# A change to a kernel

A Trainium2 kernel in raw Bass. Each change is traced through the code before it is run; then its result is given, and at the end why.

## The inputs

From the reference program:

~~~python
D_MODEL = 2048
BATCH = 1
SEQ = 256
DEPTH = 1
MEM_LEN = 256
EPS = 1e-6
ROPE_THETA = 10000.0
MLA_HEADS = 8
MLA_Q_RANK = 512
MLA_KV_RANK = 256
MLA_NOPE = 128
MLA_ROPE = 64
MLA_V = 128
ATTN_Q_BLOCK = 128
MOBA_HEADS = 8
MOBA_HEAD_DIM = 128
MOBA_BLOCK = 256
MOBA_TOPK = 3
MOBA_Q_CHUNK = 16
CROSS_HEADS = 4
CROSS_HEAD_DIM = D_MODEL // CROSS_HEADS
PEER_HEADS = 8
PEER_NKEYS = 128
PEER_N_EXPERTS = PEER_NKEYS * PEER_NKEYS
PEER_DKEY = 256
PEER_TOPK = 16
PEER_TOKEN_CHUNK = 128
MLA_OUT = MLA_HEADS * MLA_V
MOBA_WIDTH = MOBA_HEADS * MOBA_HEAD_DIM
MIX_WIDTH = MLA_OUT + MOBA_WIDTH
IN_COLS = MLA_Q_RANK + MLA_KV_RANK + MLA_ROPE + 3 * MOBA_WIDTH
IN_SPLITS = (MLA_Q_RANK,
             MLA_Q_RANK + MLA_KV_RANK,
             MLA_Q_RANK + MLA_KV_RANK + MLA_ROPE,
             MLA_Q_RANK + MLA_KV_RANK + MLA_ROPE + MOBA_WIDTH,
             MLA_Q_RANK + MLA_KV_RANK + MLA_ROPE + 2 * MOBA_WIDTH)
kernel_name = 'hybrid_mla_moba_peer_layer'
~~~

The reference program's inputs, by name, type and shape:

~~~text
x: float32 [1, 256, 2048]
mem: float32 [1, 256, 2048]
positions: int32 [1, 256]
g_attn: float32 [1, 2048]
w_in: float32 [1, 2048, 3904]
g_q_a: float32 [1, 512]
w_uq: float32 [1, 512, 1536]
g_kv_a: float32 [1, 256]
w_ukv: float32 [1, 256, 2048]
g_mla_o: float32 [1, 1024]
g_moba_o: float32 [1, 1024]
w_out: float32 [1, 2048, 2048]
g_cross: float32 [1, 2048]
g_mem: float32 [1, 2048]
w_cq: float32 [1, 2048, 2048]
w_ck: float32 [1, 2048, 2048]
w_cv: float32 [1, 2048, 2048]
w_co: float32 [1, 2048, 2048]
g_ffn: float32 [1, 2048]
w_pq: float32 [1, 2048, 2048]
sub_keys1: float32 [1, 128, 128]
sub_keys2: float32 [1, 128, 128]
expert_u: float32 [1, 16384, 2048]
expert_v: float32 [1, 16384, 2048]
g_final: float32 [2048]
~~~

## The kernel

This version passes the check below. Parts that the changes do not touch are left out, as marked.

~~~python
import math
from contextlib import ExitStack
import concourse.bass as bass
import concourse.mybir as mybir
F32 = mybir.dt.float32
F32R = mybir.dt.float32r
U32 = mybir.dt.uint32
I32 = mybir.dt.int32
ALU = mybir.AluOpType
ACT = mybir.ActivationFunctionType
AX = mybir.AxisListType.X
P = 128
EPS = 1e-6
SEQ, D = 256, 2048
T = SEQ // P
KB = D // P
Q_RANK, KV_RANK, ROPE = 512, 256, 64
HEADS, NOPE, HD = 8, 128, 128
QW = NOPE + ROPE
KVW = 2 * NOPE
C_W = Q_RANK + KV_RANK
QM0 = C_W + ROPE
KM0, VM0 = QM0 + HEADS * HD, QM0 + 2 * HEADS * HD
IN_COLS = QM0 + 3 * HEADS * HD
# ... lines 25 to 33 left out
FREQS = ROPE // 2 + HD // 2
# ... lines 35 to 67 left out
             (1, 2): [("q", 0), ("q", 1)], (1, 5): [("s", 0)],
             (2, 2): [("q", 2), ("q", 3)], (2, 3): [("p", 0)], (2, 5): [("o", 0)], (2, 6): [("s", 1)],
             (2, 7): [("o", 1)],
             (3, 2): [("q", 4), ("q", 5)], (3, 3): [("p", 1)], (3, 5): [("o", 2)], (3, 6): [("s", 2)],
             (3, 7): [("o", 3)]}
AFTER_CQ = [("q", 6), ("q", 7), ("p", 2), ("co", 0), ("s", 3), ("co", 1), ("o", 4), ("o", 5), ("co", 2), ("co", 3)]
BESIDE_CO = {(0, 1): [("p", 3)], (0, 3): [("o", 6), ("o", 7), ("co", 4), ("co", 5)], (0, 5): [("co", 6), ("co", 7)],
             **{(n, 3): [("h2", 2 * n - 2), ("h2", 2 * n - 1)] for n in (1, 2, 3)}}
BESIDE_PQ = {(0, 4): [("h2", 6), ("h2", 7)],
             **{(n, j): [(kind, 2 * n - 2), (kind, 2 * n - 1)] for n in (1, 2, 3) for j, kind in ((2, "rq"), (4, "rs"))}}
AFTER_PQ = [("rq", 6), ("rq", 7), ("rs", 6), ("rs", 7)]
def decoder_layer(nc, x, mem, positions, freqs, g_attn, w_in, g_q_a, w_uq, g_kv_a, w_ukv, g_mla_o,
                  g_moba_o, w_out, g_cross, g_mem, w_cq, w_ck, w_cv, w_co, g_ffn, w_pq, sub_keys1,
                  sub_keys2, expert_u, expert_v, g_final, out):
    ctx = ExitStack()
    with ctx:
        def sb(name, shape, dt=F32):
            return ctx.enter_context(nc.sbuf_tensor(name, shape, dt))
        def sem(name):
            return ctx.enter_context(nc.semaphore(name))
        def tiled(ap, t=T):
            return ap.rearrange("p (t n) -> p t n", t=t)
        base = (nc.sbuf_base + 63) // 64 * 64
        XT, W_AT, RAW_AT = 0, 2 * KB * SEQ, 2 * KB * SEQ + 2 * RING * UB * NCH
        PROJ_AT = RAW_AT + RING * UB * NCH
        KV_AT = PROJ_AT + T * IN_COLS
        V_AT = KV_AT + T * D
        MAP_END = V_AT + T * D
        FREE_AT = PROJ_AT + 2 * KB * SEQ
        assert FREE_AT + D + 2 * T * SEQ <= V_AT
        SLOTS = [10, 11, 14, 15, 9, 0, 2, 8, 5, 7, 1, 3, 4, 6, 12, 13]
        assert (RAW_AT, PROJ_AT, FREE_AT) == (8 * D, 10 * D, 14 * D)
        arena = sb("arena", [P, MAP_END])
        at_start = nc.alloc_sbuf_tensor_at
        xt_a, xt_b = ([at_start(f"xt_{m}_{n}", [P, KB, SEQ], F32R, offset=base + 4 * (at + k * KB * SEQ))
                       for k, n in enumerate(("hi", "lo"))] for m, at in (("a", XT), ("b", PROJ_AT)))
        w_parts = [at_start(f"w_{n}", [P, RING, UB, NCH], F32R, offset=base + 4 * (W_AT + k * RING * UB * NCH))
                   for k, n in enumerate(("hi", "lo"))]
        raw = arena[:, RAW_AT:PROJ_AT].rearrange("p (s k n) -> p s k n", s=RING, k=UB)
        proj = tiled(arena[:, PROJ_AT:KV_AT])
        key_rows = arena[:, PROJ_AT:PROJ_AT + 2 * P].rearrange("p (k n) -> p k n", k=2)
        kv_up = tiled(arena[:, KV_AT:V_AT])
        mem_rows = kv_up
        gain_wide = arena[:, FREE_AT:FREE_AT + D]
        cross_v = tiled(arena[:, V_AT:MAP_END])
        work = arena[:, XT:XT + 2 * KB * SEQ]
        xt_pq = arena[:, PROJ_AT + KB * SEQ:FREE_AT].rearrange("p (k n) -> p k n", k=KB)
        xt32 = arena[:, XT:XT + KB * SEQ].rearrange("p (k n) -> p k n", k=KB)
        STAGE = KB * SEQ + C_W // P * SEQ
        q_stage = tiled(work[:, STAGE:STAGE + T * QW])
        k_stage = tiled(work[:, STAGE + T * QW:STAGE + T * QW + T * P])
        qm_stage = tiled(work[:, STAGE + T * (QW + P):STAGE + T * (QW + 2 * P)])
        km_stage = tiled(work[:, STAGE + T * (QW + 2 * P):STAGE + T * (QW + 3 * P)])
        expert_rows = arena[:, 0:ROWS * D].rearrange("p (s n) -> p s n", s=ROWS)
        after_rows = arena[:, ROWS * D:MAP_END]
        h = sb("h", [P, T, D])
        mt = sb("mt", [P, KB, SEQ])
        scr = sb("scr", [P, T, D])
        mt_flat = mt[:, :, :].rearrange("p k n -> p (k n)")
        mt_rows = tiled(mt_flat)
        rope_tmp = [mt_flat[:, 1024 * n:1024 * n + 1024] for n in range(4)]
        rope_tmp_q = [work[:, 2048 + 512 * n:2048 + 512 * n + 512] for n in range(4)]
        qk_mla, qk_moba = work[:, 0:512], work[:, 512:1024]
        S3 = 3 * P
# ... lines 132 to 138 stand in the diff
        gains = sb("gains", [P, G_ROWS])
        pos_i = sb("pos_i", [T, P], I32)
        pos_f = sb("pos_f", [T, P])
        pos_t = sb("pos_t", [P, T])
        freq = sb("freq", [P, FREQS])
        sin = sb("sin", [P, T, FREQS])
        cos = sb("cos", [P, T, FREQS])
        ang = [mt_flat[:, 200 * n:200 * n + T * FREQS].rearrange("p (t f) -> p t f", t=T) for n in range(3)]
        keys_T = sb("keys_T", [P, 2, NKEYS])
        kr_T = sb("kr_T", [ROPE, SEQ])
        ssq = sb("ssq", [P, N_COLS])
        mean = sb("mean", [P, N_COLS])
        root = sb("root", [P, N_COLS])
        rstd = sb("rstd", [P, N_COLS])
        mx = sb("mx", [P, 8])
        nmx = sb("nmx", [P, 8])
        den = sb("den", [P, 8])
        rden = sb("rden", [P, 8])
        o = [0]
        def small(n, dt=F32):
            o[0] += n
            ap = after_rows[:, o[0] - n:o[0]]
            return ap if dt == F32 else ap.bitcast(dt)
        half_s = small(2 * NKEYS).rearrange("p (k n) -> p k n", k=2)
        half_left = small(2 * NKEYS).rearrange("p (k n) -> p k n", k=2)
        top_v = small(2 * TOPK).rearrange("p (k n) -> p k n", k=2)
        top_i = small(2 * TOPK, U32).rearrange("p (k n) -> p k n", k=2)
        top_f = small(2 * TOPK).rearrange("p (k n) -> p k n", k=2)
        cand = small(TOPK * TOPK)
        cand_left = half_left.rearrange("p k n -> p (k n)")
        best = small(TOPK)
        spot = small(TOPK, U32)
        spot_ab = small(2 * TOPK, U32).rearrange("p (k n) -> p k n", k=2)
        spot_f = small(2 * TOPK).rearrange("p (k n) -> p k n", k=2)
        hot = [small(TOPK * TOPK).rearrange("p (k a) -> p k a", k=TOPK) for _ in range(2)]
        chosen = small(2 * TOPK).rearrange("p (k n) -> p k n", k=2)
        act_in = small(TOPK)
        act_out = small(TOPK)
        weight = small(TOPK)
        final_gain = small(D)
        assert o[0] <= MAP_END - ROWS * D
        expert_id = [sb(f"expert_id{n}", [P, TOPK], U32) for n in range(2)]
        neg_best = [sb(f"neg_best{n}", [P, 1]) for n in range(2)]
        gate = [sb(f"gate{n}", [P, TOPK]) for n in range(2)]
        gate_sum = [sb(f"gate_sum{n}", [P, 1]) for n in range(2)]
        gate_inv = [sb(f"gate_inv{n}", [P, 1]) for n in range(2)]
        counts = sb("counts", [P, TOPK])
        bank = [ctx.enter_context(nc.psum_tensor(f"bank{n}", [P, NCH], F32)) for n in range(8)]
        x_landed = [sem(f"x_landed{n}") for n in range(4)]
        mem_landed, small_landed, gains_landed = sem("mem_landed"), sem("small_landed"), sem("gains_landed")
        gain_landed, out_landed = sem("gain_landed"), sem("out_landed")
        weights_landed = [sem(f"weights_landed{n}") for n in range(RING)]
        split_hi, split_lo = sem("split_hi"), sem("split_lo")
        weights_used = sem("weights_used")
        chunk_free = [sem(f"chunk_free{n}") for n in range(2)]
        turned = sem("turned")
        turned_free = [sem(f"turned_free{n}") for n in range(4)]
        turned_hi = sem("turned_hi")
        made_ident, made_consts, pos_ready = sem("made_ident"), sem("made_consts"), sem("pos_ready")
        squares, means, roots, normed = sem("squares"), sem("means"), sem("roots"), sem("normed")
        angles_reduced, angles_ready, sines_ready = sem("angles_reduced"), sem("angles_ready"), sem("sines_ready")
        rstd_ready = sem("rstd_ready")
        rotated, rotated_q = sem("rotated"), sem("rotated_q")
        residual = sem("residual")
        vec, act_own, pool_own = sem("vec"), sem("act_own"), sem("pool_own")
        vec_heads, vec_route = sem("vec_heads"), sem("vec_route")
        staged_a, staged_v = sem("staged_a"), sem("staged_v")
        head_T, head_T_a, head_T_v = sem("head_T"), sem("head_T_a"), sem("head_T_v")
# ... lines 207 to 257 left out
        def mix_half(t, n):
            half = scr[:, t, n * HEADS * P:(n + 1) * HEADS * P]
            return half if n else half.rearrange("p (h n) -> p h n", h=HEADS)
        mla_o = kv_up.rearrange("p t (h n) -> p t h n", h=HEADS)[:, :, :, 0:NOPE]
        moba_o = proj[:, :, QM0:KM0]
        mixed = [[mla_o[:, t, :, :], moba_o[:, t, :]] for t in range(T)]
        cross_p, cross_pT = (arena[:, FREE_AT + D + n:FREE_AT + D + n + T * SEQ] for n in (0, T * SEQ))
        def rotate(eng, own, ap, heads, f0, tmp, done):
            half = ap.shape[-1] // 2
            x1, x2 = ap[:, :, :, 0:half], ap[:, :, :, half:2 * half]
            c = cos[:, :, f0:f0 + half].unsqueeze(2).to_broadcast((P, T, heads, half))
            s = sin[:, :, f0:f0 + half].unsqueeze(2).to_broadcast((P, T, heads, half))
            tm = [x[:, 0:T * heads * half].rearrange("p (t h n) -> p t h n", t=T, h=heads) for x in tmp]
            own.mark(eng.tensor_tensor(tm[0], x1, c, ALU.mult))
            own.mark(eng.tensor_tensor(tm[1], x2, s, ALU.mult))
            own.mark(eng.tensor_tensor(tm[2], x1, s, ALU.mult))
            own.mark(eng.tensor_tensor(tm[3], x2, c, ALU.mult))
            own.wait()
            own.mark(eng.tensor_tensor(x1, tm[0], tm[1], ALU.subtract))
            own.link(eng.tensor_tensor(x2, tm[3], tm[2], ALU.add))
            eng.sem_inc(done, 1)
# ... lines 279 to 298 left out
                with sp.Fori(0, PAIRS) as i:
                    pair(L, i)
            for n in range(4):
                cols = slice(n * NCH, (n + 1) * NCH)
                sp.dma_start(h[:, :, cols], x[:, cols].rearrange("(t p) n -> p t n", p=P)).then_inc(x_landed[n], 16)
                if n == 0:
                    load_gains(sp, ((G_MIX, g_mla_o), (G_MIX + 8, g_moba_o), (G_CROSS, g_cross), (G_FFN, g_ffn)))
                load(n, 0, w_in, n * UB, 0)
            pair(L_in, 0, first=4)
            with sp.Fori(1, 3) as i:
                pair(L_in, i)
            pair(L_in, 3, LAST_CHUNK_IN)
            pairs(L_ck)
            pairs(L_cv)
            for n in range(3):
                for k in range(2):
                    load(UQ_U + 2 * n + k, 0, w_uq, k * UB, n * NCH)
            for n in range(4):
                load(UKV_U + n, 0, w_ukv, 0, n * NCH)
            pairs(L_out)
            pairs(L_cq)
            sp.wait_ge(turned, FIRST_STEP)
            sp.dma_start(gain_wide, bcast(g_ffn, P)).then_inc(gain_landed, 16)
            pairs(L_co)
            pairs(L_pq)
            sp.wait_ge(residual, 2)
            sp.dma_start(final_gain, bcast(g_final, P)).then_inc(gain_landed, 16)
            for n in range(2 * T):
                t, a = n // 2, n % 2 * D // 2
                sp.wait_ge(normed, n + 1)
                sp.dma_start(out[t * P:(t + 1) * P, a:a + D // 2], mt_rows[:, t, a:a + D // 2]).then_inc(out_landed, 16)
            sp.wait_ge(out_landed, 16 * 2 * T)
        @block.gpsimd
        def _(pool):
            own = Own(pool, pool_own, 2)
            pool.memset(ident[:, :], 0.0).then_inc(pool_own, 1)
            pool.memset(mask[:, :], 0.0).then_inc(pool_own, 1)
            pool.wait_ge(pool_own, 2)
            pool.affine_select(out=ident[:, :], in_=ident[:, :], compare_op=ALU.not_equal, fill=1.0, base=0,
                               pattern=[[-1, P]], channel_multiplier=1).then_inc(made_ident, 1)
            for b in (0, 2):
                pool.affine_select(out=mask[:, b * P:(b + 1) * P], in_=mask[:, b * P:(b + 1) * P],
                                   compare_op=ALU.is_ge, fill=NEG, base=0, pattern=[[-1, P]],
                                   channel_multiplier=1).then_inc(made_consts, 1)
            pool.iota(counts[:, :], pattern=[[1, TOPK]], base=0, channel_multiplier=0,
                      allow_small_or_imprecise_dtypes=True).then_inc(made_consts, 1)
            pool.wait_ge(small_landed, 16 * 4)
            pool.wait_ge(turned_free[TG["consts"][0] % 4], TG["consts"][0] // 4 + 1)
            a0, a1, a2 = ang
            pos_b = pos_t[:, :].unsqueeze(2).to_broadcast((P, T, FREQS))
            freq_b = freq[:, :].unsqueeze(1).to_broadcast((P, T, FREQS))
            own.link(pool.tensor_tensor(a0, pos_b, freq_b, ALU.mult))
            for turns in (4096.0, 1.0):
                own.link(pool.tensor_scalar(a1, a0, 1.0 / (2 * math.pi * turns), ROUND, ALU.mult, ALU.add))
                own.link(pool.tensor_scalar(a1, a1, ROUND, None, ALU.subtract))
                for part in (PI2_A, PI2_B, PI2_C):
                    own.link(pool.tensor_scalar(a2, a1, -part * turns, None, ALU.mult))
                    own.link(pool.tensor_tensor(a0, a2, a0, ALU.add))
            pool.sem_inc(angles_reduced, 1)
            pool.wait_ge(sines_ready, 1)
            chunks_out(pool, 8)
            for a, b, heads, f0 in ((C_W, QM0, 1, 0), (QM0, KM0, HEADS, ROPE // 2), (KM0, VM0, HEADS, ROPE // 2)):
                rotate(pool, own, proj[:, :, a:b].rearrange("p t (h n) -> p t h n", h=heads), heads, f0, rope_tmp,
# ... lines 362 to 368 stand in the diff
                5: (weights_used, UNITS - 4),
                7: (split_lo, UNITS),
                8: (weights_used, UNITS - 2),
                10: (weights_used, UNITS),
                14: (turned, n_groups)}
            assert UNITS % RING == 2
            def gather(head, i, parity):
                for v, table in enumerate((expert_u, expert_v)):
                    if v == 0:
                        hold(pool, routed, head + 1, passed)
                    for k in range(TOPK):
                        if v or not isinstance(head, int) or head:
                            hold(pool, rows_used, head * 2 * TOPK + v * TOPK + k - ROWS + 1, passed)
                        elif k in first_waits:
                            semaphore, value = first_waits[k]
                            hold(pool, semaphore, value, passed)
                        pool.indirect_dma_start(
                            out=expert_rows[:, SLOTS[k], :], out_offset=None, in_=table[:, :],
                            in_offset=bass.IndirectOffsetOnAxis(ap=expert_id[parity][:, k:k + 1], axis=0),
                        ).then_inc(rows_landed[k], 16)
            gather(0, 0, 0)
            gather(1, 0, 1)
            with pool.Fori(1, ROUTER_HEADS * T // 2) as i:
                gather(2 * i, i, 0)
                gather(2 * i + 1, i, 1)
        @block.scalar
        def _(act):
            own = Own(act, act_own)
            load_gains(act, ((G_ATTN, g_attn), (G_MEM, g_mem), (G_QA, g_q_a), (G_KVA, g_kv_a)))
            act.dma_start(pos_i[:, :], positions.rearrange("(t p) -> t p", p=P)).then_inc(small_landed, 16)
            act.dma_start(freq[:, :], bcast(freqs, P)).then_inc(small_landed, 16)
            act.dma_start(key_rows[:, 0, :], sub_keys1).then_inc(small_landed, 16)
            act.dma_start(key_rows[:, 1, :], sub_keys2).then_inc(small_landed, 16)
            def root_of(at, n):
                job = NORMS.index(at)
                act.wait_ge(means, job + 1)
                act.activation(root[:, at:at + n], mean[:, at:at + n], ACT.Sqrt).then_inc(roots, 1)
                act.wait_ge(rstd_ready, job + 1)
            def squares_of(at, parts):
                for n, (src, junk) in enumerate(parts):
                    ins = act.activation(junk, src, ACT.Square, accum_out=ssq[:, at + n:at + n + 1])
                ins.then_inc(squares, 1)
                root_of(at, len(parts))
            def turn_out(name, dst):
                g0, n = TG[name]
                for j in range(1, n, 2):
                    act.wait_ge(turned, g0 + j + 1)
                    act.copy(dst[:, 2 * j:2 * j + 2, :].rearrange("p k n -> p (k n)"),
                             group_bank(g0 + j)[:, :]).then_inc(turned_free[(g0 + j) % 4], 1)
            def group_hi(g, j, to, gain):
                act.wait_ge(turned, g + 1)
                src = group_bank(g)
                if gain is None:
                    ins = act.copy(to[0][:, 2 * j:2 * j + 2, :].rearrange("p k n -> p (k n)"), src[:, :])
                else:
                    for k in range(2):
                        ins = act.activation(to[0][:, 2 * j + k, :], src[:, k * SEQ:(k + 1) * SEQ], ACT.Copy,
                                             scale=gains[:, gain + 2 * j + k:gain + 2 * j + k + 1])
                ins.then_inc(turned_hi, 1)
            def turn_hi(name, gain):
                g0, n = TG[name]
                for j in range(n):
                    group_hi(g0 + j, j, xt_a, gain)
# ... lines 432 to 464 left out
            def step(kind, j):
# ... lines 466 to 479 left out
                if kind == "s":
                    act.wait_ge(cr_nmx, j + 1)
                    for t in range(T):
                        ins = act.activation(cross_p[:, t * SEQ:(t + 1) * SEQ], group_bank(g)[:, t * SEQ:(t + 1) * SEQ],
# ... lines 484 to 517 left out
                ins = act.activation(scr[:, t, :], rows[:, t, :], ACT.Square, accum_out=ssq[:, at + t:at + t + 1])
                if t == T - 1:
                    ins.then_inc(squares, 1)
            def sines():
                act.wait_ge(angles_ready, 1)
                act.activation(sin[:, :, :], ang[0], ACT.Sin)
                act.activation(cos[:, :, :], ang[1], ACT.Sin).then_inc(sines_ready, 1)
            pair_out(L_in, 0, proj_cols, norm=N_X, beside=BESIDE_IN, others={
                (0, 4): load_mem, (0, 5): lambda: square(h, N_X, 0), (0, 6): lambda: square(h, N_X, 1),
                (0, 7): lambda: root_of(N_X, T),
                (1, 1): lambda: square(mem_rows, N_MEM, 0), (1, 3): lambda: square(mem_rows, N_MEM, 1),
                (1, 4): lambda: root_of(N_MEM, T), (1, 6): sines})
            with act.Fori(1, 3) as i:
                pair_out(L_in, i, proj_cols, norm=N_X)
            pair_out(L_in, 3, proj_cols, LAST_CHUNK_IN, norm=N_X)
            turn_hi("mem", G_MEM)
            chunks_out(act, 8)
            squares_of(N_C, [(proj[:, t, a:b], cross_v[:, t, a:b])
                             for a, b in ((0, Q_RANK), (Q_RANK, C_W)) for t in range(T)])
            def scr_cols(c, n):
                return scr[:, 0, bass.ds(c * NCH, n)]
            with act.Fori(0, PAIRS) as i:
                pair_out(L_ck, i, scr_cols, norm=N_MEM)
            product(L_cv, BESIDE_CV, N_MEM, to=cross_v)
            turn_hi("c", G_QA)
            for n in range(3):
                for k in range(2):
                    split(UQ_U + 2 * n + k + LEAD)
                chunk_out(UQ_C + n, UQ_U + 2 * n + 2, scr[:, 0, n * NCH:(n + 1) * NCH], norm=N_C)
            q_rows = scr[:, :, 0:HEADS * QW]
            def stage(i):
                act.copy(q_stage, q_rows[:, :, bass.ds(i * QW, QW)])
                act.copy(k_stage, kv_up[:, :, bass.ds(i * KVW, NOPE)]).then_inc(staged_a, 1)
            for n in range(4):
                split(UKV_U + n + LEAD)
                if n == 3:
                    act.wait_ge(rotated_q, 1)
                    chunks_out(act, UKV_C + 1)
                    stage(0)
                chunk_out(UKV_C + n, UKV_U + n + 1, kv_up[:, 0, n * NCH:(n + 1) * NCH], norm=N_C + T)
            def turned_out(i):
                act.wait_ge(head_T, 3 * i + 2)
                act.copy(qk_mla, bank[4][:, :])
                act.copy(qr_T, bank[6][0:ROPE, 0:SEQ]).then_inc(head_T_a, 1)
            def head(i, left):
                for m, scale in ((0, QW ** -0.5), (1, HD ** -0.5)):
                    act.wait_ge(head_nmx, 2 * i + m + 1)
                    for t in range(T):
                        a, b = (0, P) if t == 0 else (P, S3)
                        ins = act.activation(pr[m][:, a:b], sc[m][:, a:b], ACT.Exp, scale=scale,
                                             bias=nmx[:, 2 * m + t:2 * m + t + 1],
                                             accum_out=den[:, 2 * m + t:2 * m + t + 1])
                    ins.then_inc(head_P, 1)
                if left > 0:
                    turned_out(i + 1)
                if left > 1:
                    stage(i + 2)
                act.wait_ge(head_PT, 2 * i + 1)
                act.copy(prT[0], bank[0][:, 0:S3]).then_inc(head_PT_a, 1)
                act.wait_ge(head_rden, 2 * i + 1)
                hold(act, head_O, 2 * i + 1, passed)
                for t in range(T):
                    ins = act.activation(kv_up[:, t, bass.ds(i * KVW, NOPE)], bank[2][:, t * P:(t + 1) * P],
                                         ACT.Copy, scale=rden[:, t:t + 1])
# ... lines 582 to 587 stand in the diff
                head(i, 2)
            head(HEADS - 2, 1)
            head(HEADS - 1, 0)
            act.wait_ge(head_O_a, HEADS)
            act.wait_ge(head_O_v, HEADS)
            turn_hi("mix", G_MIX)
            def residual_norm(at, count):
                def square(t):
                    act.wait_ge(residual, count)
                    ins = act.activation(scr[:, t, :], h[:, t, :], ACT.Square, accum_out=ssq[:, at + t:at + t + 1])
                    if t == T - 1:
                        ins.then_inc(squares, 1)
                return {(0, 5): lambda: square(0), (0, 6): lambda: square(1), (0, 7): lambda: root_of(at, T)}
            def stage_first():
                group_out(act, STEP_G["rs", 0])
                act.copy(half_s.rearrange("p k n -> p (k n)"), scr[:, 0, 0:2 * NKEYS]).then_inc(half_staged, 1)
            def mix_square(n, t):
                at = N_MIX + n * T + t
                ins = act.activation(mix_half(t, n), mixed[t][n], ACT.Square, accum_out=ssq[:, at:at + 1])
                if (n, t) == (1, T - 1):
                    ins.then_inc(squares, 1)
                    root_of(N_MIX, 2 * T)
            product(L_out, BESIDE_OUT, others={(0, 0): lambda: mix_square(0, 0), (0, 1): lambda: mix_square(0, 1),
                                               (0, 2): lambda: mix_square(1, 0), (0, 3): lambda: mix_square(1, 1)})
            product(L_cq, BESIDE_CQ, N_H1, residual_norm(N_H1, 1))
            for kind, j in AFTER_CQ:
                step(kind, j)
            product(L_co, BESIDE_CO)
            product(L_pq, BESIDE_PQ, N_H2, {**residual_norm(N_H2, 2), (1, 6): stage_first})
            for kind, j in AFTER_PQ:
                step(kind, j)
            heads = ROUTER_HEADS * T
            scores = scr[:, :, :].rearrange("p t n -> p (t n)")
            def stage(head):
                hold(act, half_used, head, passed)
                act.copy(half_s.rearrange("p k n -> p (k n)"),
                         scores[:, bass.ds(head * 2 * NKEYS, 2 * NKEYS)]).then_inc(half_staged, 1)
            def gates(head, parity):
                act.wait_ge(routed, head + 1)
                act.activation(gate[parity][:, :], best, ACT.Exp, bias=neg_best[parity][:, 0:1],
                               accum_out=gate_sum[parity][:, 0:1]).then_inc(gates_ready, 1)
            def gelu(head):
                act.wait_ge(rows_used, head * 2 * TOPK + TOPK)
                act.activation(act_out, act_in, ACT.Gelu).then_inc(activated, 1)
            gates(0, 0)
            groups_out(act, n_groups)
            stage(1)
            def head_pairs(a, b):
                with act.Fori(a, b) as i:
                    for parity in range(2):
                        head_no = 2 * i + parity
                        gelu(head_no)
                        gates(head_no + 1, 1 - parity)
                        stage(head_no + 2)
            head_pairs(0, heads // 4)
            act.wait_ge(residual, 3)
            squares_of(N_OUT, [(h[:, 0, :], scr[:, 0, :])])
            head_pairs(heads // 4, heads // 2 - 1)
            gelu(heads - 2)
            gates(heads - 1, 1)
            gelu(heads - 1)
            act.activation(root[:, N_OUT:N_OUT + 1], mean[:, N_OUT:N_OUT + 1], ACT.Sqrt)
            act.wait_ge(residual, 4)
            squares_of(N_OUT + 1, [(h[:, 1, 0:D // 2], scr[:, 1, 0:D // 2])])
        @block.vector
        def _(dve):
            own = Own(dve, vec)
# ... lines 655 to 671 left out
            def group_lo(g, j, to, gain):
# ... lines 673 to 676 left out
                for k in range(2):
                    if gain is None:
                        ins = dve.tensor_tensor(lo[:, 2 * j + k, :], src[:, k * SEQ:(k + 1) * SEQ],
                                                hi[:, 2 * j + k, :].bitcast(F32), ALU.subtract)
                    else:
                        ins = dve.scalar_tensor_tensor(
                            out=lo[:, 2 * j + k, :], in0=src[:, k * SEQ:(k + 1) * SEQ],
# ... lines 684 to 730 left out
            def step(kind, j):
# ... lines 732 to 734 left out
                if kind == "consts":
                    dve.wait_ge(turned, g + 1)
                    dve.tensor_copy(pos_t[:, :], group_bank(g)[:, 0:T])
                    own.link(dve.tensor_copy(keys_T[:, :, :],
# ... lines 739 to 751 left out
                if kind == "s":
                    dve.wait_ge(turned, g + 1)
                    own.link(dve.tensor_reduce(mx[:, 0:T], tiled(group_bank(g)[:, :]), AX, ALU.max))
                    dve.tensor_scalar(nmx[:, 0:T], mx[:, 0:T], -(D // CROSS_HEADS) ** -0.5, None,
                                      ALU.mult).then_inc(cr_nmx, 1)
                if kind == "p":
# ... lines 758 to 760 left out
                    own.link(dve.reciprocal(rden[:, 0:T], den[:, 0:T]))
# ... lines 762 to 787 left out
            own.link(dve.tensor_copy(gains[:, :], bank[4][:, 0:G_ROWS]))
# ... lines 789 to 797 left out
            def arguments():
                dve.wait_ge(angles_reduced, 1)
                a0, a1 = ang[0], ang[1]
                own.link(dve.tensor_scalar(a0, a0, 3.1415925, -3.1415925, ALU.min, ALU.max))
                own.link(dve.scalar_tensor_tensor(out=a1, in0=a0, scalar=-1.0, in1=a0, op0=ALU.mult, op1=ALU.max))
# ... lines 803 to 817 left out
            dve.tensor_copy(kr_T[:, :], group_bank(g)[0:ROPE, 0:SEQ]).then_inc(turned_free[g % 4], 1)
# ... lines 819 to 836 left out
            def maxima(i):
                step = Own(dve, vec_heads, HEAD_STEPS * i)
                for m, scale in ((0, QW ** -0.5), (1, HD ** -0.5)):
# ... lines 840 to 872 left out
            head(0, HEADS - 1)
            with dve.Fori(1, HEADS - 2) as i:
                head(i, 2)
            head(HEADS - 2, 1)
            head(HEADS - 1, 0)
# ... lines 878 to 881 left out
            product(L_out, BESIDE_OUT, add=[N_MIX, N_MIX + T],
                    others={(0, 3): lambda: norm_of(N_MIX, [(2 * T, HEADS * HD)])})
# ... lines 884 to 887 left out
            product(L_co, BESIDE_CO, add=[None])
            residual_done(L_pq.c0)
            heads = ROUTER_HEADS * T
            r = Own(dve, vec_route)
            def top16(r, values, left, tops, places):
                r.link(dve.max(tops[:, 0:8], values))
                r.mark(dve.match_replace(left, tops[:, 0:8], values, LEAST))
                r.mark(dve.max_index(places[:, 0:8], tops[:, 0:8], values))
                r.wait()
                r.link(dve.max(tops[:, 8:16], left))
                r.link(dve.max_index(places[:, 8:16], tops[:, 8:16], left))
            def route_half(head, s):
                if s == 0:
                    dve.sem_clear(vec_route)
                    hold(dve, half_staged, head + 1, passed)
                    r.n = 0
                top16(r, half_s[:, s, :], half_left[:, s, :], top_v[:, s, :], top_i[:, s, :])
                if s == 1:
                    dve.sem_inc(half_used, 1)
            def route_cands(head):
                r.mark(dve.tensor_copy(top_f[:, :, :], top_i[:, :, :]))
                r.mark(dve.tensor_tensor(cand.rearrange("p (a b) -> p a b", a=TOPK),
                                         top_v[:, 0, :].unsqueeze(2).to_broadcast((P, TOPK, TOPK)),
                                         top_v[:, 1, :].unsqueeze(1).to_broadcast((P, TOPK, TOPK)), ALU.add))
                r.wait()
            def route_best(head):
                if not isinstance(head, int) or head:
                    hold(dve, gates_ready, head, passed)
                top16(r, cand, cand_left, best, spot)
                r.mark(dve.tensor_scalar(spot_ab[:, 0, :], spot, 4, None, ALU.logical_shift_right))
                r.mark(dve.tensor_scalar(spot_ab[:, 1, :], spot, TOPK - 1, None, ALU.bitwise_and))
                r.wait()
                r.link(dve.tensor_copy(spot_f[:, :, :], spot_ab[:, :, :]))
            def route_ids(head, parity):
                for s in range(2):
                    r.mark(dve.tensor_tensor(hot[s], spot_f[:, s, :].unsqueeze(2).to_broadcast((P, TOPK, TOPK)),
                                             counts[:, :].unsqueeze(1).to_broadcast((P, TOPK, TOPK)), ALU.is_equal))
                r.wait()
                for s in range(2):
                    r.mark(dve.tensor_tensor(hot[s], hot[s],
                                             top_f[:, s, :].unsqueeze(1).to_broadcast((P, TOPK, TOPK)), ALU.mult))
                r.wait()
                for s in range(2):
                    r.mark(dve.tensor_reduce(chosen[:, s, :], hot[s], AX, ALU.add))
                r.wait()
                if not isinstance(head, int) or head >= 2:
                    dve.wait_ge(rows_used, (head - 1) * 2 * TOPK)
                r.mark(dve.tensor_scalar(neg_best[parity][:, :], best[:, 0:1], -1.0, None, ALU.mult))
                r.link(dve.scalar_tensor_tensor(out=expert_id[parity][:, :], in0=chosen[:, 0, :], scalar=float(NKEYS),
                                                in1=chosen[:, 1, :], op0=ALU.mult, op1=ALU.add))
                dve.sem_inc(routed, 1)
            def route(head, parity):
                route_half(head, 0)
                route_half(head, 1)
                route_cands(head)
                route_best(head)
                route_ids(head, parity)
            def token_rows(t):
                own.mark(dve.scalar_tensor_tensor(out=mt_rows[:, t, :], in0=h[:, t, :],
                                                  scalar=rstd[:, N_H2 + t:N_H2 + t + 1],
                                                  in1=gain_wide, op0=ALU.mult, op1=ALU.mult))
            dve.wait_ge(made_consts, 3)
            dve.wait_ge(gain_landed, 16)
# ... lines 951 to 957 stand in the diff
                for k in range(TOPK):
                    dve.wait_ge(rows_landed[k], 32 * head + 16)
                    dve.tensor_tensor_reduce(expert_rows[:, SLOTS[k], :], expert_rows[:, SLOTS[k], :], mt_rows[:, t, :], 1.0, 0.0,
                                             ALU.mult, ALU.add, act_in[:, k:k + 1]).then_inc(rows_used, 1)
            def combine(head, t, parity):
                dve.sem_clear(vec_route)
                r = Own(dve, vec_route)
                dve.wait_ge(gates_ready, head + 1)
                r.link(dve.reciprocal(gate_inv[parity][:, :], gate_sum[parity][:, :]))
                dve.wait_ge(activated, head + 1)
                r.link(dve.scalar_tensor_tensor(out=weight, in0=act_out, scalar=gate_inv[parity][:, 0:1],
                                                in1=gate[parity][:, :], op0=ALU.mult, op1=ALU.mult))
                for k in range(TOPK):
                    dve.wait_ge(rows_landed[k], 32 * head + 32)
                    dve.wait_ge(rows_used, head * 2 * TOPK + TOPK + k)
                    dve.scalar_tensor_tensor(out=h[:, t, :], in0=expert_rows[:, SLOTS[k], :], scalar=weight[:, k:k + 1],
                                             in1=h[:, t, :], op0=ALU.mult, op1=ALU.add).then_inc(rows_used, 1)
            for t in range(T):
                first = ROUTER_HEADS * t
                stop = ROUTER_HEADS // 2 - (t == T - 1)
                def pair(i, last=False):
                    for parity in range(2):
                        head_no = first + 2 * i + parity
                        dots(head_no, t)
                        if not (last and parity):
                            route(head_no + 1, 1 - parity)
                        combine(head_no, t, parity)
                if t == 0:
                    pair(0)
                with dve.Fori(1 if t == 0 else 0, stop) as i:
                    pair(i)
                if t == T - 1:
                    pair(stop, True)
                dve.wait_ge(rows_used, heads // T * (t + 1) * 2 * TOPK)
                dve.sem_inc(residual, 1)
                if t == T - 1:
                    own.link(dve.tensor_tensor_reduce(scr[:, 1, D // 2:D], h[:, t, D // 2:D], h[:, t, D // 2:D], 1.0, 0.0,
                                                      ALU.mult, ALU.add, ssq[:, N_COLS - 1:N_COLS]))
                    dve.wait_ge(squares, NORMS.index(N_OUT + t) + 1)
                    own.link(dve.tensor_tensor(ssq[:, N_OUT + t:N_OUT + t + 1], ssq[:, N_OUT + t:N_OUT + t + 1],
                                               ssq[:, N_COLS - 1:N_COLS], ALU.add))
                norm_of(N_OUT + t, [(1, D)])
                dve.wait_ge(gain_landed, 32)
                for a in range(0, D, D // 2):
                    dve.scalar_tensor_tensor(out=mt_rows[:, t, a:a + D // 2], in0=h[:, t, a:a + D // 2],
                                             scalar=rstd[:, N_OUT + t:N_OUT + t + 1], in1=final_gain[:, a:a + D // 2],
                                             op0=ALU.mult, op1=ALU.mult).then_inc(normed, 1)
        @block.tensor
        def _(pe):
            def turn(name, rows):
                g0, n = TG[name]
                for j in range(n):
                    g = g0 + j
                    if g >= 4:
                        pe.wait_ge(turned_free[g % 4], g // 4)
                    for k in range(2):
                        for t in range(T):
                            ins = pe.transpose(group_bank(g)[:, (2 * k + t) * P:(2 * k + t + 1) * P],
                                               rows(t, 2 * j + k), ident[:, :])
                    ins.then_inc(turned, 1)
            def chunk(c, units, i=0, n=NCH, free=None, kb0=0, ahead=None, operand=xt_a,
                      groups=None):
                if free is not None:
# ... lines 1021 to 1047 left out
            def step(kind, j):
# ... lines 1049 to 1084 left out
                if kind == "s":
                    for q in range(CB // 2):
                        group_out(pe, STEP_G["q", j * CB // 2 + q])
                    for t in range(T):
                        for k in range(CB):
                            ins = pe.matmul(to[:, t * SEQ:(t + 1) * SEQ], xt32[:, CB * j + k, t * P:(t + 1) * P],
                                            mt[:, CB * j + k, :], start=(k == 0), stop=(k == CB - 1))
                if kind == "p":
                    group_out(pe, STEP_G["s", j])
                    for n in range(T * SEQ // P):
                        ins = pe.transpose(to[:, n * P:(n + 1) * P], cross_p[:, n * P:(n + 1) * P], ident[:, :])
                if kind == "o":
                    hd, t = j // T, j % T
                    group_out(pe, STEP_G["p", hd])
                    for m in range(SEQ // P):
                        at = t * SEQ + m * P
                        ins = pe.matmul(to[:, :], cross_pT[:, at:at + P], cross_v[:, m, hd * NCH:(hd + 1) * NCH],
                                        start=(m == 0), stop=(m == SEQ // P - 1))
# ... lines 1103 to 1138 left out
            for t in range(T):
                ins = pe.transpose(group_bank(g)[0:ROPE, t * P:(t + 1) * P], proj[:, t, C_W:QM0], ident[:, :])
# ... lines 1141 to 1144 left out
            def head_turns(i):
                for m, (staged, out, q, k) in enumerate(((staged_a, head_T_a, q_stage, k_stage),
# ... lines 1147 to 1155 left out
                    if m == 0:
                        for t in range(T):
                            ins = pe.transpose(bank[6][0:ROPE, t * P:(t + 1) * P], q[:, t, P:QW], ident[:, :])
# ... lines 1159 to 1167 left out
            def head_scores(i):
                for m, (qk, b, ready) in enumerate(((qk_mla, 3, head_T_a), (qk_moba, 7, head_T_v))):
# ... lines 1170 to 1172 left out
                    for t in range(T):
                        to = bank[b][:, 0:P] if t == 0 else bank[b][:, P:S3]
                        ins = pe.matmul(to, qk[:, t * P:(t + 1) * P], qk[:, SEQ:SEQ + (t + 1) * P],
                                        start=True, stop=(m == 1))
                        if m == 0:
                            ins = pe.matmul(to, qr_T[:, t * P:(t + 1) * P], kr_T[:, 0:(t + 1) * P],
                                            start=False, stop=True)
                    ins.then_inc(head_S, 1)
            def head(i, last=False):
# ... lines 1182 to 1196 left out
                for m, ready in enumerate((head_PT_a, head_PT_v)):
                    pe.wait_ge(ready, i + 1)
                    v = [kv_up[:, t, bass.ds(i * KVW + NOPE, NOPE)] if m == 0 else
# ... lines 1200 to 1202 left out
                    pe.matmul(o_bank[:, P:SEQ], prT[m][:, P:2 * P], v[0], start=True, stop=False)
                    pe.matmul(o_bank[:, P:SEQ], prT[m][:, 2 * P:S3], v[1], start=False, stop=True).then_inc(head_O, 1)
            head_scores(0)
            head(0)
            with pe.Fori(1, HEADS - 1) as i:
                head(i)
            head(HEADS - 1, True)
            pe.wait_ge(head_O_a, HEADS)
            pe.wait_ge(head_O_v, HEADS)
            turn("mix", lambda t, kb: mla_o[:, t, kb, :] if kb < HEADS else
                 moba_o[:, t, (kb - HEADS) * P:(kb - HEADS + 1) * P])
# ... lines 1214 to 1224 left out
def kernel(**inputs):
# ... lines 1226 to 1230 left out
    freqs = _np.concatenate([
        _np.exp(_np.arange(n // 2, dtype=_np.float32) * _np.float32(-2.0 * math.log(10000.0) / n))
        for n in (ROPE, HD)]).astype(_np.float32)
# ... lines 1234 to 1241 left out
    args.append(nc.dram_tensor("out_dram", (SEQ, D), F32, kind="ExternalOutput").ap())
    decoder_layer(nc, *args)
    r = _run(nc, [arrays], core_ids=[0])
    return r.results[0]["out_dram"].reshape(1, SEQ, D)
~~~

## The check

Each version is built for the chip and then run in the instruction-level simulator with its race detector on. The run must end, and the outputs must be finite and agree with the reference within bounds. A version can fail by a data race, a semaphore race, a deadlock, NaN or inf, wrong values, a read of memory that it has not written, or a refusal by the build. The simulator fills memory that was never written with NaN and refuses most reads of bytes that still belong to an earlier tile.

## Change 1, to the kernel above

~~~diff
--- before.py
+++ after.py
@@ -132,7 +132,8 @@
         sc = [work[:, 1024 + S3 * n:1024 + S3 * n + S3] for n in range(2)]
         pr = [work[:, 1792 + S3 * n:1792 + S3 * n + S3] for n in range(2)]
         prT = [work[:, 2560 + S3 * n:2560 + S3 * n + S3] for n in range(2)]
-        qr_T = work[0:ROPE, 3328:3584]
+        QR_AT = STAGE + T * (QW + 3 * P)
+        qr_T = work[0:ROPE, QR_AT:QR_AT + SEQ]
         ident = sb("ident", [P, P])
         mask = sb("mask", [P, S3])
         gain_rows = sb("gain_rows", [G_ROWS, P])
@@ -362,7 +363,8 @@
                        rotated)
             chunks_out(pool, UKV_C)
             q_rows = scr[:, :, 0:HEADS * QW].rearrange("p t (h n) -> p t h n", h=HEADS)
-            rotate(pool, own, q_rows[:, :, :, NOPE:QW], HEADS, 0, rope_tmp_q, rotated_q)
+            for a, b in ((0, 1), (1, HEADS)):
+                rotate(pool, own, q_rows[:, :, a:b, NOPE:QW], b - a, 0, rope_tmp_q, rotated_q)
             first_waits = {
                 0: (weights_used, L_pq.u0),
                 4: (split_lo, UNITS - 2),
@@ -582,6 +584,7 @@
                 ins.then_inc(head_O_a, 1)
             turned_out(0)
             chunks_out(act, L_out.c0)
+            act.wait_ge(rotated_q, 2)
             stage(1)
             head(0, HEADS - 1)
             with act.Fori(1, HEADS - 2) as i:
@@ -951,7 +954,7 @@
             product(L_pq, BESIDE_PQ, norm=N_H2, others={
                 (0, 7): lambda: norm_of(N_H2, [(T, D)]), (1, 0): lambda: token_rows(0), (1, 6): lambda: token_rows(1),
                 (1, 7): lambda: (own.wait(), route_half(0, 0)), (2, 0): lambda: route_half(0, 1),
-                (2, 1): lambda: route_cands(0), (2, 3): lambda: route_best(0), (2, 5): lambda: route_ids(0, 0)})
+                (2, 1): lambda: route_cands(0), (2, 2): lambda: route_best(0), (2, 3): lambda: route_ids(0, 0)})
             for kind, j in AFTER_PQ:
                 step(kind, j)
             def dots(head, t):
~~~

### Trace

1. Hunks in order.
   - `qr_T` moves from `work[0:ROPE, 3328:3584]` to `QR_AT`.
   - Pool's query rotation splits into head 0 and heads 1 to 7, both on `rope_tmp_q`; `rotated_q` now gets two increments.
   - ScalarE adds `act.wait_ge(rotated_q, 2)` before `stage(1)`.
   - VectorE runs `route_best(0)` at (2, 2) instead of (2, 3) and `route_ids(0, 0)` at (2, 3) instead of (2, 5), so `routed` reaches 1 earlier.

2. Address of `qr_T`. `STAGE` = 16·256 + 6·256 = 5632. `QR_AT` = 5632 + 2·(192 + 384) = 6784, so the slice is 6784:7040. `work` has 8192 columns. `km_stage` ends at 5632 + 2·576 = 6784, so the two touch without overlap. `STAGE` is defined above the new line. Partitions 0 to 63 are as before.

3. Does another tenant still use 6784:7040? That range is blocks 10 and 11 of `xt_a` lo. The "c" operand has six blocks and ends at 5632. Earlier full-width operands feed products issued before the UQ and UKV ones. ScalarE writes `qr_T` after `act.wait_ge(head_T, 3 * i + 2)`, from PE transposes of rows staged after those products. The Trainium skill states that matmuls start and complete in program order, so the old reads are over. Afterwards, `turn("mix", ...)` rewrites the range, but PE first waits `head_O_a` and `head_O_v` at HEADS, after the last score matmul. The range is clean on both sides.

4. Why it had to move: `rope_tmp_q` covers work 2048:4096, and the old 3328:3584 lay inside it. `turned_out(0)` now runs possibly during Pool's second rotation. It writes `qk_mla` at 0:512 and `qr_T` at 6784, both outside the temporaries.

5. Can another head buffer meet the second rotation? `sc` is 1024:1792, below 2048; `qk_moba` is 512:1024. `pr` is 1792:2560 and `prT` is 2560:3328, and these do overlap. `pr` is written by the Exp in `head(0)`, which follows the wait for 2 on ScalarE. `prT[0]` is ScalarE's own later copy. `prT[1]` needs PE's transpose of `pr[1]`, which hangs on `head_P` from that Exp. Every overlapping write descends from the new wait.

6. Rows in `scr`. `stage(0)` reads `q_rows` columns 0:192, head 0 with its rope part 128:192, after `rotated_q` 1. The second rotation touches only rope columns of heads 1 to 7, from 320 on. `stage(1)` reads 192:384 and follows the wait for 2; `stage(2)` to `stage(7)` come later on ScalarE. No byte is shared early.

7. Rotation shapes and reuse. Head 0 needs 2·1·32 = 64 columns per temporary, heads 1 to 7 need 2·7·32 = 448, both under 512. The one-head shape is already used for `C_W:QM0`. Do the second call's writes to `tm` overtake the first call's reads? The first ends with `own.mark` on x1 and `own.link` on x2, then `sem_inc`; the rotary loop over `proj` reuses `rope_tmp` three times in this way. The body of `Own` is left out, but its printed uses make `link` a mark with a wait.

8. Semaphore `rotated_q`: both increments come from Pool in sequence, so a wait for 1 can be met first only by the first and a wait for 2 only by both. Pool's second call waits on nothing but its own work, so ScalarE's new wait closes no cycle.

9. Routing order on VectorE stays: halves at (1, 7) and (2, 0), candidates (2, 1), best (2, 2), ids (2, 3). `route_cands` ends with `r.wait()`. `cand_left` aliases `half_left`, last read in `route_half(0, 1)`. `route_best(0)` skips `gates_ready` and `route_ids(0, 0)` skips `rows_used`, so the earlier place can block on nobody. `counts` was covered by `made_consts`.

10. Does an earlier `routed` let a gather land too soon? k=0 and k=1 (slots 10, 11, `xt_b` hi) wait `weights_used` at `L_pq.u0`. Slot 14 is `gain_wide`, read by `token_rows`, finished by `own.wait()` at (1, 7). Slot 15 covers `cross_p` and `cross_pT`, consumed before L_co. From k=4 the `split_lo`, `weights_used` and `turned` waits hold; slots 12 and 13, with `xt_pq`, come last behind `turned, n_groups`. None leaned on (2, 5).

11. Weighing: no fault was found. The riskiest access is Pool's second use of `rope_tmp_q` beside head 0; `act.wait_ge(rotated_q, 2)` closes it against `pr`, and the move to 6784 closes it against `qr_T`. The forecast is a pass, with some doubt for the unseen head lines.

Verdict before the run: it passes the check (chance of passing: 90 in 100).

### Result

The version passed the check.

## Why change 1 passed

A near version failed with a data race:

~~~text
RaceCondition: Single-core race (core 0)
WRITE(arena) without proper synchronization with prior op READ(arena) which is Pool instruction #58, but this WRITE is only synchronized with Pool instructions through #52.
Prior Instruction I-1243 :  PL TensorTensor out=[dt.float32@scr_set+352:[[4096, 128], [2048, 2], [192, 7], [1, 32]]] in=[dt.float32@arena_set+3584:[[36480, 128], [1, 448]], dt.float32@arena_set+3072:[[36480, 128], [1, 448]]] op=AluOpType.add  update:S[pool_own]++1
Current Instruction I-2673 : ACT TensorCopy out=[dt.float32@arena_set+3328:[[36480, 64], [1, 256]]] in=[dt.float32@bank6_set:[[512, 64], [1, 256]]]  update:S[head_T_a]++1
~~~

From that version to this one:

~~~diff
--- before.py
+++ after.py
@@ -133,5 +133,6 @@
         pr = [work[:, 1792 + S3 * n:1792 + S3 * n + S3] for n in range(2)]
         prT = [work[:, 2560 + S3 * n:2560 + S3 * n + S3] for n in range(2)]
-        qr_T = work[0:ROPE, 3328:3584]
+        QR_AT = STAGE + T * (QW + 3 * P)
+        qr_T = work[0:ROPE, QR_AT:QR_AT + SEQ]
         ident = sb("ident", [P, P])
         mask = sb("mask", [P, S3])
~~~

The easiest place to break is ScalarE's `turned_out(0)`. It runs after `stage(0)`, which waits only for `rotated_q` 1, and before the new `act.wait_ge(rotated_q, 2)`. Pool can therefore still be rotating heads 1 to 7. That call uses 448 columns of each `rope_tmp_q` buffer: 2048:2496, 2560:3008, 3072:3520 and 3584:4032.

The near version kept `qr_T` at 3328:3584, so `act.copy(qr_T, ...)` writes over 3328:3520 of the third temporary. The message names this pair: Pool's final `add`, I-1243, reads arena 3584 and 3072 with 448 elements, and I-2673 writes arena 3328 on 64 partitions. ScalarE was ordered only through Pool #52, and the read is #58. Pool instructions #53 to #58 are six, which matches the six `tensor_tensor` instructions of one `rotate` call.

`QR_AT = STAGE + T * (QW + 3 * P)` is 6784, so `qr_T` is 6784:7040, beyond the temporaries and beside the end of `km_stage`. The remaining overlaps, `pr` and `prT`, are written in `head(0)` and later, behind the wait for 2. In the kernel before the change one `rotate` covered all heads, so `rotated_q` 1 already ordered the old `qr_T`.

The deciding rule comes from the message and the code: a write by one engine needs an ordering wait after every earlier read of the same bytes by another engine.

On a chip. No chip run of this version is shown, and a pass in the simulator leaves that open.

The trace in hindsight. The forecast was right. Step 4 decided it: the old range lies in the temporaries while `turned_out(0)` may run beside the second rotation, and the new range does not. Step 5 closed `pr` with the wait for 2.

Step 10 is false where it says `cross_p` and `cross_pT` were "consumed before L_co". `BESIDE_CO` runs `("p", 3)` at (0, 1) and `("o", 6)`, `("o", 7)` at (0, 3) beside L_co; that is still before L_pq, so its conclusion stands.

Steps 5 and 7 leaned on left-out lines for PE's transpose of `pr[1]` and for `Own`. The pass settles in the simulator the doubt over the unseen head lines.

To carry over. When one producer call is split and its consumer is released after the first part, check every buffer written between the early wait and the late wait against the scratch of the part still running, not only against the data it produces.
